# A change to a kernel

A Trainium2 kernel in raw Bass. Each change is traced through the code before it is run; then its result is given, and at the end why.

## The inputs

From the reference program:

~~~python
D_MODEL = 1024
BATCH = 1
SEQ = 256
DEPTH = 1
CHUNK = 64
N_MEM = 256
EPS = 1e-6
NEG_INF = -1e30
N_NORMS = 6
BRANCH_DIM = D_MODEL // 2
N_BRANCH = 3
HEAD_DIM = 64
A_Q_HEADS = BRANCH_DIM // HEAD_DIM
A_KV_HEADS = 2
A_GROUP = A_Q_HEADS // A_KV_HEADS
A_Q_DIM = A_Q_HEADS * HEAD_DIM
A_KV_DIM = A_KV_HEADS * HEAD_DIM
WINDOW = 128
WINDOW_CHUNKS = WINDOW // CHUNK
ATT_BLOCK = 128
SGU_CHUNK = 128
SGU_GROUPS = 4
SGU_DIM = BRANCH_DIM
SGU_GROUP_DIM = SGU_DIM // SGU_GROUPS
POOL_WINDOWS = (2, 4, 8, 16)
POOL_GROUPS = 4
POOL_DIM = BRANCH_DIM
POOL_GROUP_DIM = POOL_DIM // POOL_GROUPS
IN_SIZES = (A_Q_DIM, A_KV_DIM, A_KV_DIM, SGU_DIM, SGU_DIM, POOL_DIM, N_BRANCH * D_MODEL)
IN_DIM = A_Q_DIM + 2 * A_KV_DIM + 2 * SGU_DIM + POOL_DIM + N_BRANCH * D_MODEL
MEM_HEADS = 4
MEM_HEAD_DIM = 128
MEM_DIM = MEM_HEADS * MEM_HEAD_DIM
D_FF = 4 * D_MODEL
DEPTH_2 = 2
N_A = DEPTH_2 // 2
N_B = DEPTH_2 - N_A
N_HEADS = D_MODEL // HEAD_DIM
N_META = 16
BLOCK = 128
CONV_WIDTH = 3
def setup_inputs(seed=0):
    out = dict(first_inputs(seed))
    for name, value in second_inputs(seed + 1).items():
        if name != "x":
            out[name + "_2"] = value
    return out
def setup_inputs(seed=0):
    import zlib
    import numpy as np
    out = dict(_drawn_inputs(seed))
    spreads = {}
    factors = {'attn_sinks': 8.0,
     'norm_mix_g_2': 5.196,
     'norm_ffn_g_2': 4.959,
     'ffn_conv_b_2': 8.0,
     'rw_w1_2': 8.0,
     'rw_w2_2': 8.0,
     'rw_a0_2': 4.356,
     'rw_a1_2': 4.645,
     'rw_a2_2': 4.725,
     'rw_lnx_g_2': 64.0,
     'rw_lnx_b_2': 64.0,
     'kv_norm_g_2': 26.658,
     'final_norm_g_2': 8.082}
    for name, (base, spread) in spreads.items():
        noise = np.random.default_rng([zlib.crc32(name.encode()), seed]).standard_normal(out[name].shape)
        drawn = base * np.exp(spread * noise) if base else spread * noise
        out[name] = __import__('jax').numpy.asarray(drawn.astype(out[name].dtype))
    for name, factor in factors.items():
        out[name] = (out[name] * factor).astype(out[name].dtype)
    return out
~~~

## The kernel

This version passes the check below. Parts that the changes do not touch are left out, as marked.

~~~python
from contextlib import ExitStack
from dataclasses import dataclass
import numpy as np
import concourse.bass as bass
from concourse import mybir
ALU = mybir.AluOpType
ACT = mybir.ActivationFunctionType
F32 = mybir.dt.float32
AX_X = mybir.AxisListType.X
P = 128
D = 1024
KT = D // P
S = 256
META = 16
L = S + META
RING = 8
BLK = 8 * P
# ... lines 18 to 20 left out
GB = 4
# ... lines 22 to 24 left out
F2 = 2816 // P
# ... lines 26 to 32 left out
FIRST = {}
_n = 0
for _name, _count in STREAM:
    FIRST[_name] = _n
    _n += _count
N_BLOCKS = _n
COLS = {}
# ... lines 40 to 44 left out
    COLS[_name] = _n
    _n += _count
N_COLS = _n
# ... lines 48 to 50 left out
def shape_constants():
# ... lines 52 to 73 left out
    back = np.zeros((P, KT, P))
# ... lines 75 to 84 left out
    at, n = {}, 0
    for k, v in parts.items():
        at[k] = (n, n + v.shape[1])
# ... lines 88 to 90 left out
N_CONSTS = CONST_AT["stick_mask"][0]
class Chain:
    def __init__(self, eng, sem):
        self.eng, self.sem, self.n, self.loop = eng, sem, 0, None
    def __call__(self, ins):
        ins.then_inc(self.sem, 1)
# ... lines 97 to 103 left out
class Marks:
    def __init__(self, sem, names):
        self.sem, self.names, self.next = sem, names.split(), 0
    def reach(self, ins, name):
        assert self.names[self.next % len(self.names)] == name, (self.names[self.next], name)
        self.next += 1
        ins.then_inc(self.sem, 1)
    def wait(self, eng, name, it=None):
        n = self.names.index(name) + 1
        eng.wait_ge(self.sem, n if it is None else it * len(self.names) + n)
class Steps:
    def __init__(self, sem, steps):
        self.sem, self.at, n = sem, {}, 0
        for step in steps.split():
            name, count = step.split(":")
            self.at[name], n = n, n + int(count)
    def wait(self, eng, name, n=1):
        eng.wait_ge(self.sem, self.at[name] + n)
@dataclass
class Seven:
    first: int
    t: int
    groups: list
    banks: tuple
    place: dict
    i0: int
    n: int
    off: int
    own: bool
    chained: tuple = ()
    chain0: int = 0
    order: tuple = (1, 6, 7, 4, 5, 2, 3)
    marks: tuple = (6, 4, 2)
    pair0: int = 0
    group0: int = 0
    sums0: int = 0
    def block(self, i, g=0):
        return self.first + 2 * (len(self.groups) * i + g)
    def pair(self, i):
        return self.pair0 + self.nth(i)
    def group(self, i, g):
        return self.group0 + len(self.groups) * self.nth(i) + g
    def pairs(self):
        return self.chained or range(self.i0, self.n)
    def nth(self, i):
        return self.chained.index(i) if self.chained else i - self.i0
    def two_before(self, i):
        return (self.chained[self.nth(i) - 2] if self.nth(i) >= 2 else -1) if self.chained else i - 2
    def turn(self, i):
        return self.nth(i) % 2 if self.chained else i % 2
    def taken(self, i):
        return self.off + 2 * (self.two_before(i) + 1)
class Space:
    def __init__(self, tensor, width):
        self.t, self.width, self.at = tensor, width, 0
# ... lines 159 to 170 left out
def program(nc, stream, x_t, mem_t, meta_t, cols_d, consts_d, sinks_d, ws_t, b_sp, w_pool,
            w1_d, a1_d, g1_d, w2_d, a2_d, g2_d, out_t):
    with ExitStack() as ctx:
        def sem(name):
            return ctx.enter_context(nc.semaphore(name))
        ring = ctx.enter_context(nc.sbuf_tensor("ring", [P, RING, BLK], F32))
        consts = ctx.enter_context(nc.sbuf_tensor("consts", [P, N_CONSTS], F32))
        cols = ctx.enter_context(nc.sbuf_tensor("cols", [P, N_COLS], F32))
        res = ctx.enter_context(nc.sbuf_tensor("res", [P, KT, L], F32))
        small = ctx.enter_context(nc.sbuf_tensor("small", [P, 64], F32))
        rs = ctx.enter_context(nc.sbuf_tensor("rs", [P, L], F32))
        width = (212863 // 4) - (RING * BLK + N_CONSTS + N_COLS + KT * L + 64 + L) - 16
        width -= width % 8
        arena = ctx.enter_context(nc.sbuf_tensor("arena", [P, width], F32))
        ps = ctx.enter_context(nc.psum_tensor("ps", [P, 8, 512], F32))
# ... lines 186 to 193 left out
        def over(a, n):
            return a.unsqueeze(1).to_broadcast([P, n, a.shape[1]])
# ... lines 196 to 251 left out
        used = sem("blocks_used")
# ... lines 253 to 259 left out
        sqd, summed, rooted, normed = sem("squared"), sem("summed"), sem("rooted"), sem("normed")
# ... lines 261 to 277 left out
        stored = sem("stored")
        NORM = {n: i + 1 for i, n in enumerate(
            ["mem", "in", "sgu", "out", "hm", "ym", "hf", "yf",
             "r1", "f1", "kv", "f2", "fin"])}
        T2 = L // 2
        K0 = META - 4
        L2 = L - K0
        def tokens(name):
            return slice(K0 if name in ("sb_q", "sb_o", "ffb_up", "ffb_down", "ffb") else 0, L)
        def compact(buf):
            n = buf.shape[1]
            return buf.rearrange("p n t -> p (n t)")[:, 0:n * L2].rearrange("p (n t) -> p n t", n=n)
        EVEN_FIRST, EVEN_MARKS = (1, 5, 2, 3, 6, 7, 4), (5, 2, 6)
        SPLIT = {1: (0, 0), 6: (0, 1), 7: (1, 0), 4: (1, 1), 5: (2, 0), 2: (2, 1), 3: (3, 0)}
        WIDE = {7: (0, 0), 5: (0, 1), 4: (1, 0), 3: (1, 1), 1: (2, 0), 6: (2, 1), 2: (2, 2)}
        WIDE_UP = {7: (0, 0), 5: (0, 1), 4: (0, 2), 3: (0, 3), 6: (1, 0), 2: (1, 1), 1: (2, 0)}
# ... lines 294 to 300 stand in the diff
        SEVEN, n_pairs, n_groups, n_sums = {}, 0, 0, 0
        for name, y, sums in (("gate", Seven(FIRST["in"] + 6, P, [4], (2, 0), TIGHT, 0, IN_PAIRS, 0, True), 1),
                              ("out", Seven(FIRST["out"], P, [4], (0, 2), TIGHT, 0, 4, GB, True, order=EVEN_FIRST,
                                            marks=EVEN_MARKS), 2),
                              ("mem_k", Seven(FIRST["mem_kv"], P, [4], (4, 6), TIGHT, 0, 2, GB, False, order=EVEN_FIRST,
                                              marks=EVEN_MARKS), 0),
                              ("upq", Seven(FIRST["up"], P, [4], (3, 0), WIDE_UP, UH // 2, FF // 2, -UH, True), 1),
                              ("down", Seven(FIRST["down"], P, [4] * 4, (4, 0), SPLIT, 0, 4, 0, True), 4),
                              ("rw_k", Seven(FIRST["rw_k"], T2, [4], (0, 4), WIDE, 0, 4, GB, True), 1),
                              ("rw_o", Seven(FIRST["rw_o"], T2, [4], (0, 4), SPLIT, 1, 4, GB, True), 1),
                              ("ffa_up", Seven(FIRST["ffa_up"], T2, [4], (0, 4), CHAIN, 1, F2, GB, True, CHAINED), 2),
                              ("ffa_down", Seven(FIRST["ffa_down"], T2, [4, 4, 3], (4, 0), SPLIT, 0, 4, 0, True), 6),
                              ("sb_k", Seven(FIRST["sb_k"], T2, [4], (4, 0), WIDE, 1, 4, GB, True), 1),
                              ("sb_q", Seven(FIRST["sb_v"], L2 // 2, [4], (4, 0), WIDE, 0, 4, GB, False), 2),
                              ("sb_o", Seven(FIRST["sb_o"], L2 // 2, [4], (0, 4), SPLIT, 1, 4, GB, True), 1),
                              ("ffb_up", Seven(FIRST["ffb_up"], L2 // 2, [4], (0, 4), CHAIN, 1, F2, GB, True, CHAINED, len(CHAINED)), 2),
                              ("ffb_down", Seven(FIRST["ffb_down"], L2 // 2, [4, 4, 3], (4, 0), SPLIT, 0, 4, 0, True), 6)):
            y.pair0, y.group0, y.sums0 = n_pairs, n_groups, n_sums
            SEVEN[name] = y
            n_pairs, n_groups = n_pairs + len(y.pairs()), n_groups + len(y.groups) * len(y.pairs())
            n_sums += sums
        def product_at(y, i, p, more=1):
# ... lines 323 to 327 left out
        products, w_summed, p1_kept, x_summed = sem("products"), sem("weights_summed"), sem("p1_kept"), sem("x_summed")
# ... lines 329 to 331 left out
        two = Space(arena, width)
# ... lines 333 to 343 left out
        two.at = 4 * KT * L
        twa, twa_back, tg1_first, tg0 = two.take(L), two.take(L), two.take(L), s16b
        two.at = lora_at
# ... lines 347 to 354 left out
        two.at = lora_at
# ... lines 356 to 370 left out
        two.at = lora_at + KT * (64 + 64 + 160) + 4 * D + 4 * KT * L
        en = two.take(KT, L)
        dec = two.take(KT, NC)
        two.at = chunk_at
        gram = [two.take(KT, 2, 2 * CH) for _ in range(NC)]
        gram = gram[2:] + gram[:2]
        low = [two.take(KT, 2, CH) for _ in range(2)]
        uv = [two.take(KT, 2, CH) for _ in range(2)]
        rhs_ = two.take(2, KT // 2 * CH)
        states = [two.take(KT, CH) for _ in range(2)]
        tmt = [two.take(KT * CH) for _ in range(NC)]
        two.at = lw_at
        tm = [two.take(KT * CH) for _ in range(2)]
        ysb = [two.take(KT * CH) for _ in range(2)]
        assert two.at <= lw_at + KT * L
        three = Space(arena, width)
        hf = three.take(KT, L)
        sqb = three.take(KT, L)
        cu = three.take(4, L)
        act2 = three.take(F2, L)
# ... lines 391 to 396 stand in the diff
        at += 3 * F2 // 2 * (L // 2)
        WSUM["ffn"] = [arena[:, at + 2048 * n:at + 2048 * (n + 1)].rearrange("p (n k m) -> p n k m", n=4, k=4)
                       for n in range(2)]
        assert at + 4096 <= KT * L * 7 + 4 * L + F2 * L
        act2_at = KT * L * 2 + 4 * L
        act2_4 = arena[:, act2_at:act2_at + F2 * L].rearrange("p (k b t) -> p k b t", k=F2 // 2, b=2)
        at = KT * L * 7 + 4 * L + F2 * L
        QUADS["ffn"] = [arena[:, at + 2 * L * n:at + 2 * L * (n + 1)].rearrange("p (n t) -> p n t", n=4)
                        for n in range(2)]
        uu_of, cu_of, act2_of = [{"ffa": x, "ffb": compact(x)} for x in (uu, cu, act2)]
        SRC = {"down": act_up4, "ffa_down": act2_4,
# ... lines 408 to 410 left out
        at = three.at
# ... lines 412 to 468 left out
        four.at = KT * L
# ... lines 470 to 473 left out
        assert four.at <= KT * L * 2 + 4 * L + F2 * L
        ZC = [0, L2, L2 + L - P]
# ... lines 476 to 481 left out
        for name in ("upq", "rw_r", "rw_k", "rw_v", "lora", "exp_kk", "exp_rk", "rw_o", "ffa_up", "ffa_down",
                     "sb_k", "sb_v", "sb_q", "sb_o", "ffb_up", "ffb_down"):
            ev[name] = sem("ev_" + name)
        ld_l = sem("ld_lora")
        mixed, mix_part, gated = sem("mixed"), sem("mixed_slices"), sem("gated")
        lora_mm, head_mm = sem("lora_mm"), sem("head_mm")
# ... lines 488 to 494 stand in the diff
        y_dve = Steps(sem("y_dve"), "gated_a:4 gated_b:1")
        TA, TB = META + CH * (NC - 2), CH
        PART_A, PART_B = slice(0, TA), slice(TA, L)
# ... lines 498 to 500 left out
        assert head_at + 2 * P <= width
# ... lines 502 to 537 left out
        ffc, ffs, ffm = sem("conv_tap"), sem("conv_silu"), sem("conv_product")
        res_sq, res_scaled, sq_added = sem("res_squared"), sem("res_scaled"), sem("squares_added")
        conv_done = sem("conv_summed")
        hq_scaled, final = sem("queries_scaled"), sem("final_slices")
        k_z, k_vt, k_vk, k_soft, k_zr, k_l1, k_l, k_sfx, k_arg, k_w, k_o, k_od = [
# ... lines 543 to 561 stand in the diff
                if i < 3:
                    pe.wait_ge(sq_part, i + 1)
                else:
                    pe.wait_ge(sqd, 4)
# ... lines 566 to 576 left out
            pool2.wait(pe, "wa_scaled")
# ... lines 578 to 584 left out
            pe.wait_ge(rooted, 9)
# ... lines 586 to 636 left out
            pool2.wait(pe, "g2_filled")
# ... lines 638 to 697 left out
            def total_of(i, bank):
                pe.wait_ge(sq_added, i + 1)
                at = slice(K0 if i >= 2 else 0, L)
                mm(gps(bank, L - at.start), const("mean"), sqb[:, 0, at], True, False)
                if i == 3:
                    pe.wait_ge(res_sq, 8 * i + 7)
                    mm(gps(bank, L - at.start), const("mean"), sqb[:, 6, at], False, False)
                pe.wait_ge(res_sq, 8 * i + 8)
                mm(gps(bank, L - at.start), const("mean"), sqb[:, 7, at], False, True).then_inc(summed, 1)
            def ffn(name, i, before):
                up, down = name + "_up", name + "_down"
                pe.sem_inc(ev[up], GB)
                pe.wait_ge(ev[before], GB + 6)
                for m in range(F2):
                    if m in CHAINED:
                        if m == 3:
                            pe.wait_ge(rooted, 10 + i)
                        seven_products(pe, mm, up, only=m)
                        continue
                    for s in (2 * m, 2 * m + 1):
# ... lines 718 to 721 left out
                        elif m:
                            pe.wait_ge(ev[up], GB + s - (3 if m - 1 in CHAINED else 1))
                        for k in range(KT):
                            if s == 0:
                                pe.wait_ge(res_scaled, 8 * i + k + 1)
                            at = tokens(name)
                            last = mm(gps(3 + 4 * (s % 2), L - at.start), ring[:, b % RING, k * P:(k + 1) * P],
                                      hf[:, k, at], k == 0, k == KT - 1)
                        last.then_inc(used, 1)
                        if s == 0:
                            total_of(i, 4)
                pe.wait_ge(ev[up], GB + 2 * F2 - 2)
                seven_products(pe, mm, down, lambda: pe.wait_ge(ev[up], GB + 2 * F2))
            ffn("ffa", 0, "rw_o")
            pe.wait_ge(ev["ffa_up"], GB + 2 * F2)
            pe.sem_inc(ev["sb_k"], GB)
            pe.wait_ge(ev["ffa_down"], 6)
            tiles("sb_k", FIRST["sb_k"], 2, hf, L, bank0=4, norm=lambda k: pe.wait_ge(res_scaled, 8 + k + 1),
                  after=lambda: total_of(1, 7))
# ... lines 741 to 751 left out
            tiles("sb_o", FIRST["sb_o"], 2, compact(oT), L2)
            seven_products(pe, mm, "sb_o")
            ffn("ffb", 2, "sb_o")
            total_of(3, 4)
        def seven_products(pe, mm, name, second=None, only=None, within=None, ahead=None):
            y = SEVEN[name]
            scaled = bool(y.chained) and only >= SCALED_FROM
            b11, b12, b21, b22 = x_quarters(name, scaled)
            t1, t2, t3, t4 = x_summed_quarters(name, scaled)
            x_of = {1: b11, 2: b21, 3: b22, 4: t4, 5: t1, 6: t2, 7: t3}
            order_of = CHAIN_ORDER if y.chained else y.order
            lead, end = [{y.place[p][0]: p for p in order} for order in (order_of[::-1], order_of)]
            if scaled and only == SCALED_FROM:
                pe.wait_ge(x_summed, y.sums0 + 3)
            for i in y.pairs() if only is None else (only,):
                if y.taken(i) > 0:
                    pe.wait_ge(ev[name], y.taken(i))
                if second and i == y.i0 + 1:
                    second()
                for g, n in enumerate(y.groups):
# ... lines 772 to 779 left out
                    if i == y.i0 and not ahead:
                        pe.wait_ge(x_summed, y.sums0 + {"down": g + 1, "ffa_down": 2 * g + 2, "ffb_down": 2 * g + 2,
# ... lines 782 to 809 left out
        def keep_first_product(act, name, i):
            y = SEVEN[name]
            act.wait_ge(products, 3 * y.pair(i) + (3 if y.place[2][0] == y.place[1][0] and not y.chained else 1))
# ... lines 813 to 815 left out
        def keep_fifth_product(act, name, i):
            y = SEVEN[name]
            act.wait_ge(products, 3 * y.pair(i) + 2)
            nc.scalar.copy(QUADS[name][y.turn(i)][:, 3, 0:y.t], product_at(y, i, 5)).then_inc(partial_kept, 1)
        def keep_partial_sum(act, name, i, n):
            y = SEVEN[name]
            if n == 2:
                act.wait_ge(products, 3 * y.pair(i) + 3)
            else:
                act.wait_ge(used, y.block(i + 1))
            nc.scalar.copy(QUADS[name][y.turn(i)][:, n - 1, 0:y.t], product_at(y, i, 1)).then_inc(partial_kept, 1)
# ... lines 827 to 843 left out
        def x_sums(link, tt, name, at=slice(None), scaled=False, count=True):
            b11, b12, b21, b22 = [x[:, at, :] for x in x_quarters(name, scaled)]
            t1, t2, t3, t4 = [x[:, at, :] for x in x_summed_quarters(name, scaled)]
            link(tt(t1, b12, b11, ALU.subtract))
            link(tt(t2, b22, t1, ALU.subtract))
            tt(t3, b22, b12, ALU.subtract)
            last = tt(t4, b21, t2, ALU.subtract)
            if count:
                last.then_inc(x_summed, 1)
        def seven_vector(dve, tt, name, quads, then=None, ready=1):
# ... lines 854 to 863 left out
        def chunk_tensor(pe, mm, value):
# ... lines 865 to 878 left out
            def grams(c):
                for hq in range(2):
                    if c == 0 and hq == 0:
                        pe.wait_ge(scan_fed, 1)
                    if c:
                        pe.wait_ge(gram_masked, 4 * (c - 1) + 2 * hq + 2)
# ... lines 885 to 1187 left out
        def second_scalar(act, link, f, root):
# ... lines 1189 to 1209 left out
            def lora_kept(j, bank):
                act.wait_ge(lora_mm, j + 1)
                if j < 16:
                    n = j // 2
                    ins = f((bb if j % 2 else lw)[:, n, :], gps(bank), ACT.Sigmoid, bias=col("a0" if j % 2 else "w0", n))
                else:
                    ins = cp(gg[:, j - 16, :], gps(bank))
                ins.then_inc(ev["lora"], 1)
# ... lines 1218 to 1222 left out
            for i in range(4):
                if i == 3:
# ... lines 1225 to 1227 left out
                    f(en, cum, ACT.Exp, scale=-1.0).then_inc(decays_up, 1)
# ... lines 1229 to 1266 left out
            ffn_scalar(act, f, root, "ffb", 1, 12)
            nc.scalar.preload_act_table_set("natural_log_exp_and_others")
            residual_scalar(act, f, "ffb_down", ("fin_g", 0), seven=0)
            root(4, slice(0, L2), which=13)
        def residual_scalar(act, f, name, gain, seven):
            for j in range(KT):
                if j % 2 == 0 and j >= 2 * seven:
                    keep_first_product(act, name, j // 2)
                act.wait_ge(ev[name], SEVEN[name].off + j + 1)
                at = tokens(name)
                f(sqb[:, j, at], res[:, j, at], ACT.Square).then_inc(res_sq, 1)
                f(hf[:, j, at], res[:, j, at], ACT.Copy, scale=col(gain[0], gain[1] + j)).then_inc(res_scaled, 1)
        def ffn_scalar(act, f, root, name, layer, which):
            root(4, slice(0, L - tokens(name).start), which=which)
            uu, cu = uu_of[name], cu_of[name]
# ... lines 1282 to 1302 stand in the diff
                if c < NC - 1:
                    act.wait_ge(turned, 2 * c + 1)
                    if c >= 2:
                        act.wait_ge(p_ready, c - 1)
                    for n in range(2):
                        src = ps[:, 6 + n, :].rearrange("p (q a j) -> p q a j", q=KT // 2, a=2)
                        dst = low[c % 2][:, 4 * n:4 * n + 4, :, :]
                        if c:
                            ins = cp(dst, src)
                        else:
                            ins = f(dst, src, ACT.Copy, scale=const("meta_rows")[:, 0:1])
                        ins.then_inc(low_copied, 1)
# ... lines 1315 to 1320 left out
            def keep(c, m=1):
                li = LEVELS.index(m) + 1 if m > 1 else 0
                act.wait_ge(u_ready[c % 2], past(c, 1) + li + 1)
                part = (lambda x: x) if c else first_half
                cp(part(tm[c % 2]), part(ps[:, 2 * (c % 2), :])).then_inc(t_kept[c % 2], 1)
# ... lines 1326 to 1343 left out
            def inverse(name, bank, part, t):
                y_pe.wait(act, "sum_" + name)
                link(f(s16a[:, part], ps[:, bank, 0:t], ACT.Ln, bias=gn_eps_c, scale=1.0 / 64))
                f(s16a[:, part], s16a[:, part], ACT.Exp, scale=-0.5).then_inc(y_act.sem, 1)
# ... lines 1348 to 1398 left out
        def stick_scalar(act, f, t):
            if t < KT:
# ... lines 1401 to 1406 left out
                f(e, e, ACT.Exp, scale=-1.0).then_inc(k_soft, 1)
# ... lines 1408 to 1412 left out
        def second_vector(dve, link, v, tt, stt, ts, inverse_root, take):
# ... lines 1414 to 1471 left out
            for q in range(KT):
                ins = v.tensor_tensor_scan(cum[:, q, :], const("scan"), lw[:, q, :], 0.0, ALU.mult, ALU.add)
# ... lines 1474 to 1520 left out
            def gate(name, src, part, ns):
                tt(kkn[:, ns, part], src, gg[:, ns, part], ALU.mult).then_inc(y_dve.sem, 1)
# ... lines 1523 to 1549 left out
            def quads_to_res(name, i, which, queries=False):
# ... lines 1551 to 1556 left out
                def add_squares(j):
                    dve.wait_ge(res_sq, 8 * which + j)
# ... lines 1559 to 1589 left out
            def quads_scaled(name, i, dst):
# ... lines 1591 to 1603 left out
                tt(dst, dst, over(rs[:, at], 2), ALU.mult).then_inc(ev[name], 2)
# ... lines 1605 to 1625 left out
            dve.wait_ge(res_scaled, 8 * 1)
# ... lines 1627 to 1631 left out
            dve.wait_ge(res_scaled, 8 * 2)
            x_sums(link, tt, "sb_k")
            inverse_root(11)
            for j in range(2):
                dve.wait_ge(used, FIRST["sb_k"] + j + 1)
                tt(kT[:, j, :], gps(4 + j), rs[:, 0:L], ALU.mult).then_inc(ev["sb_k"], 1)
# ... lines 1638 to 1645 left out
            for t in range(KT + 2):
                stick_vector(dve, t, tt, stt, ts, cpv)
            dve.wait_ge(k_od, KT)
            x_sums(link, tt, "sb_o")
# ... lines 1650 to 1652 left out
            weight_sums(dve, tt, "ffb_up", 1, 0)
            dve.wait_ge(res_scaled, 8 * 3)
            x_sums(link, tt, "ffb_up")
            inverse_root(12)
            ffn_vector(dve, link, tt, stt, "ffb", 1, quads_chained)
# ... lines 1658 to 1672 stand in the diff
                else:
                    for s in (2 * m, 2 * m + 1):
                        dve.wait_ge(used, b + s + 1)
                        tt(uu[:, s % 4, :], gps(3 + 4 * (s % 2), width), rs[:, 0:width], ALU.mult).then_inc(ev[up], 1)
                if m + 2 in CHAINED:
                    weight_sums(dve, tt, up, m + 2, 0)
                if m == 2:
                    for j in range(4):
                        last = tt(hf_scaled[name][:, 2 * j:2 * j + 2, :], hf[:, 2 * j:2 * j + 2, tokens(name)],
                                  over(rs[:, 0:width], 2), ALU.mult)
                    link(last)
                if m == 4:
# ... lines 1685 to 1707 stand in the diff
            ident = over(const("ident64"), KT)
            def blocks_of_row(x):
                return x.rearrange("p (q j) -> p q j", q=KT)
            def grams(c):
                for hq in range(2):
                    dve.wait_ge(gram_ready, 2 * c + hq + 1)
                    for p in range(2):
                        tt(gram[c][:, 4 * hq:4 * hq + 4, p, :],
                           ps[:, 4 + 2 * hq + p, :].rearrange("p (q j) -> p q j", q=4),
                           over(const("causal" if c else "causal0"), 4), ALU.mult).then_inc(gram_masked, 1)
# ... lines 1718 to 1840 left out
        def stick_vector(dve, t, tt, stt, ts, cpv):
# ... lines 1842 to 1851 left out
            if t >= 2:
                dve.wait_ge(k_o, t - 1)
                cpv(compact(oT)[:, t - 2, :], ps[:, 6, 0:L2]).then_inc(k_od, 1)
            if t < KT:
                dve.wait_ge(used, value_block(t) + 1)
                tt(vT[:, t, :], ps[:, 3 - t % 2, 0:L], rs[:, 0:L], ALU.mult).then_inc(ev["sb_v"], 1)
# ... lines 1858 to 1864 left out
            if t < KT:
                dve.wait_ge(k_soft, 3 * t + 3)
                dve.wait_ge(k_l1, t + 1)
                stt(out=ll[b], in0=ll[b], scalar=-1.0, in1=e, op0=ALU.mult, op1=ALU.subtract).then_inc(k_l, 1)
        block = ctx.enter_context(nc.Block())
        @block.sync
        def _(sp):
            gains = COLS["g_norm"] + 8
            sp.dma_start(cols[:, 0:gains], cols_d[:, 0:gains]).then_inc(ld_gains, 16)
            sp.dma_start(ring[:, 0, :], stream[0]).then_inc(landed[0], 16)
            sp.dma_start(merged[:, 6:8, :], x_t[:, 6:8, :]).then_inc(ld_x[3], 16)
            sp.dma_start(cols[:, gains:], cols_d[:, gains:]).then_inc(ld_cols, 16)
            for b in range(1, RING):
                sp.dma_start(ring[:, b, :], stream[b]).then_inc(landed[b], 16)
            def in_order(b0, b1):
                turns = (b1 - b0) // RING
                with sp.Fori(0, turns) as i:
                    for b in range(b0, b0 + RING):
                        sp.wait_ge(used, i * RING + (b - RING + 1))
                        sp.dma_start(ring[:, b % RING, :], stream[bass.ds(i * RING + b, 1)].rearrange(
                            "o p c -> p (o c)")).then_inc(landed[b % RING], 16)
                for b in range(b0 + turns * RING, b1):
                    sp.wait_ge(used, b - RING + 1)
                    sp.dma_start(ring[:, b % RING, :], stream[b]).then_inc(landed[b % RING], 16)
            def in_pairs(name):
                y = SEVEN[name]
                per = len(y.groups)
                for i in range(4):
                    for g in range(per):
                        for r in range(2):
                            b = y.block(i, g) + r
                            sp.wait_ge(used, b - RING + 1)
                            sp.dma_start(ring[:, b % RING, :], stream[y.first + per * (2 * i + r) + g]
                                         ).then_inc(landed[b % RING], 16)
            def queries_ahead_of_values():
                order = [FIRST[name] + j for name in ("sb_q", "sb_v") for j in range(KT)]
                for b, src in enumerate(order, FIRST["sb_v"]):
                    sp.wait_ge(used, b - RING + 1)
                    sp.dma_start(ring[:, b % RING, :], stream[src]).then_inc(landed[b % RING], 16)
# ... lines 1904 to 1915 left out
        def _(pe):
# ... lines 1917 to 1966 left out
            for i in range(IN_PAIRS):
# ... lines 1968 to 1974 left out
                if i == 3:
                    pe.wait_ge(rooted, 2)
# ... lines 1977 to 1997 left out
            pe.wait_ge(rooted, 3)
# ... lines 1999 to 2026 left out
            def values(c, k, probs, first, last):
                for kv in range(2):
                    r = slice(64 * kv, 64 * kv + 64)
                    ins = mm(ps[r, 6 + c, :], vtok[:, k, r], probs[:, 4 * kv:4 * kv + 4, :], first, last)
# ... lines 2031 to 2058 left out
            def out_ready(p):
                if p == 1:
                    pe.wait_ge(merged_done, 1)
                elif p == 5:
                    pe.wait_ge(x_summed, SEVEN["out"].sums0 + 1)
                elif p == 2:
                    pe.wait_ge(merged_done, 2)
                elif p == 6:
                    pe.wait_ge(x_summed, SEVEN["out"].sums0 + 2)
# ... lines 2068 to 2079 left out
            pe.wait_ge(rooted, 4)
# ... lines 2081 to 2104 left out
            pe.wait_ge(rooted, 5)
# ... lines 2106 to 2173 left out
            def total_hf():
                pe.wait_ge(rooted, 7)
# ... lines 2176 to 2193 left out
                    last = mm(ps[:, 6, 0:S], const("mean"), sq[:, k, :], k == 0, k == KT - 1)
                return last
            for i in range(4):
# ... lines 2197 to 2203 stand in the diff
        def _(act):
            link = Chain(act, act_chain)
            f = nc.scalar.activation
            def root(bank, at, scale=1.0, which=0):
                act.wait_ge(summed, which)
                link(f(rs[:, at], ps[:, bank, 0:at.stop - at.start], ACT.Ln, bias=eps_c, scale=scale))
                f(rs[:, at], rs[:, at], ACT.Exp, scale=-0.5).then_inc(rooted, 1)
# ... lines 2211 to 2226 left out
            for j in range(4, 6):
                act.wait_ge(used, b + j + 1)
                f(qkv[:, j, :], ps[:, j % GB, 0:S], ACT.Copy).then_inc(ev["qkvs"], 1)
# ... lines 2230 to 2268 left out
            for g in range(4):
                last = f(yc[:, g, :], ps[:, 2 + g // 2, (g % 2) * S:(g % 2 + 1) * S], ACT.Copy,
                         scale=col("pool_scale", g))
# ... lines 2272 to 2277 left out
            def squares_of_y(j0, j1):
                for j in range(j0, j1):
                    if j % 2 == 0:
                        keep_first_product(act, "down", j // 2)
                    act.wait_ge(ev["down"], j + 1)
# ... lines 2283 to 2289 left out
            def squares_of_out(i):
                act.wait_ge(ev["out"], GB + 2 * i + 2)
                for j in (2 * i, 2 * i + 1):
                    square(sq[:, j, :], y1[:, j, :])
                    tail_act.wait(act, "out", 2 * j + 1)
                    f(y1[:, j, :], y1[:, j, :], ACT.Copy, scale=col("g_norm", 8 + j)).then_inc(tail_act.sem, 1)
# ... lines 2296 to 2302 left out
            for i in range(4):
                tail_dve.wait(act, "res_out", i + 1)
                for k in (2 * i, 2 * i + 1):
                    f(h[:, k, :], xr[:, k, :], ACT.Copy, scale=col("g_norm", 16 + k)).then_inc(tail_act.sem, 1)
# ... lines 2307 to 2310 left out
            for e in range(8):
                act.wait_ge(mm_m, e // 4 + 1)
                ins = f(msc[:, e, :], ps[:, 4 + e // 2, (e % 2) * 256:(e % 2) * 256 + 256], ACT.Exp,
                        bias=small[:, 16 + e:17 + e], scale=128 ** -0.5, accum_out=small[:, 24 + e:25 + e])
                ins.then_inc(mm_p, 1)
# ... lines 2316 to 2332 left out
            def scaled_hf(hh):
                for k in range(KT):
                    tail_dve.wait(act, ("res_ym0", "res_ym1")[hh], k // 4 + 1)
                    f(h[:, k, HALVES[hh]], xr[:, k, HALVES[hh]], ACT.Copy,
                      scale=col("g_norm", 32 + k)).then_inc(tail_act.sem, 1)
# ... lines 2338 to 2356 left out
            for i in range(UH // 2, FF // 2):
                keep_first_product(act, "upq", i)
                if i == UH // 2 + 1:
                    tail_pe.wait(act, "hf_summed")
                    link(f(rs2, ps[:, 7, 0:S], ACT.Ln, bias=eps_c))
                    f(rs2, rs2, ACT.Exp, scale=-1.0).then_inc(tail_act.sem, 1)
# ... lines 2363 to 2372 left out
        def _(dve):
            link = Chain(dve, dve_chain)
            v = nc.vector
            tt, stt, ts = v.tensor_tensor, v.scalar_tensor_tensor, v.tensor_scalar
            def inverse_root(which):
                dve.wait_ge(rooted, which)
# ... lines 2379 to 2393 left out
            for i in range(1, 4):
                tail_act.wait(dve, "x_squared", i + 1)
                ins = tt(sq[:, 0:2, :], sq[:, 0:2, :], sq[:, 2 * i:2 * i + 2, :], ALU.add)
                if i < 3:
                    link(ins)
                else:
                    ins.then_inc(arms_dve.sem, 1)
# ... lines 2401 to 2403 left out
            for i in range(4):
                c = slice(2 * i, 2 * i + 2)
                tt(h[:, c, :], hu[:, c, :], over(rs[:, 0:S], 2), ALU.mult).then_inc(norm_part if i < 3 else normed, 1)
# ... lines 2407 to 2410 left out
            for j in range(4):
                dve.wait_ge(used, FIRST["in"] + j + 1)
                tt(qkv[:, j, :], ps[:, 4 + j, 0:S], rs[:, 0:S], ALU.mult).then_inc(ev["qfirst"], 1)
# ... lines 2414 to 2491 left out
            for c in range(2):
                part = yb[:, :, c * P:(c + 1) * P]
# ... lines 2494 to 2496 left out
                ins = tt(part, part, su[:, :, c * P:(c + 1) * P], ALU.mult)
# ... lines 2498 to 2502 left out
            for at, u in enumerate(ARMS):
# ... lines 2504 to 2511 left out
                else:
                    tt(tmp[:, br, :], g, src, ALU.mult).then_inc(ev["branch"], 1)
                    dve.wait_ge(ev["branch"], GB + at + 1)
                    ins = tt(merged[:, n, :], merged[:, n, :], tmp[:, br, :], ALU.add)
                    if at in (20, 23):
                        ins.then_inc(merged_done, 1)
# ... lines 2518 to 2528 left out
                elif at == 20:
# ... lines 2530 to 2532 left out
                    tt(t1, b12, b11, ALU.subtract).then_inc(x_summed, 1)
            dve.wait_ge(x_summed, SEVEN["out"].sums0 + 1)
# ... lines 2535 to 2537 left out
            tt(t4, b21, t2, ALU.subtract).then_inc(x_summed, 1)
# ... lines 2539 to 2582 left out
            for j in range(4):
                tail_pe.wait(dve, "queries", j + 1)
                tt(qm[:, j, :], ps[:, j, 0:S], rs[:, 0:S], ALU.mult).then_inc(ev["mem_q"], 1)
# ... lines 2586 to 2592 left out
            for c in range(2):
# ... lines 2594 to 2596 left out
                part = msc[:, 4 * c:4 * c + 4, :]
                tt(part, part, tot.unsqueeze(2).to_broadcast([P, 4, 2 * P]), ALU.mult).then_inc(mm_n, 1)
# ... lines 2599 to 2616 left out
            def residual_ym(hh):
                r = rs[:, HALVES[hh]]
                tail_act.wait(dve, ("ym_scaled0", "ym_scaled1")[hh])
                dve.wait_ge(rooted, 6 + hh)
# ... lines 2621 to 2642 left out
            def quads_squared(i):
# ... lines 2644 to 2656 left out
                stt(out=dst, in0=quarters, scalar=0.0, in1=quarters, op0=ALU.max, op1=ALU.mult).then_inc(up_sq, 1)
# ... lines 2658 to 2691 left out
        def _(pool):
# ... lines 2693 to 2695 left out
            for n in (4, 2, 1):
                ins = g.tensor_tensor(y1[:, 0:n, :], y1[:, 0:n, :], y1[:, n:2 * n, :], ALU.add)
                if n > 1:
                    link(ins)
                else:
                    ins.then_inc(mem_added, 1)
# ... lines 2702 to 2709 left out
            for k in range(4):
# ... lines 2711 to 2713 left out
                ins = g.tensor_tensor(pcp[:, k, META:L], src[:, k, META:L], pcp[:, k, META:L], ALU.subtract)
                if k < 3:
                    link(ins)
                else:
                    ins.then_inc(pl_w, 1)
            pool.wait_ge(ld_l, 16 * 7)
            pool.wait_ge(ev["down"], 2)
# ... lines 2721 to 2723 left out
            for n, which in enumerate((1, 4)):
                at = COLS["rw_mix"] + 8 * which
                back, now = small[:, 16 + 16 * n:24 + 16 * n], small[:, 24 + 16 * n:32 + 16 * n]
                link(g.tensor_tensor(back, gain, cols[:, at:at + KT], ALU.mult))
                link(g.tensor_tensor(now, gain, back, ALU.subtract))
            for n in range(2):
                half = slice(64 * n, 64 * n + 64)
                back, now = [small[:, 16 + 16 * n + x:24 + 16 * n + x].unsqueeze(2).to_broadcast([P, KT, 64])
                             for x in (0, 8)]
                link(g.tensor_tensor(wa_back[:, :, half], wa_now[:, :, half], back, ALU.mult))
                ins = g.tensor_tensor(wa_now[:, :, half], wa_now[:, :, half], now, ALU.mult)
                if n == 0:
                    link(ins)
                else:
                    pool2.reach(ins, "wa_scaled")
# ... lines 2739 to 2747 stand in the diff
    b = w.reshape(kt, P, n // P, P).transpose(2, 1, 0, 3)
    return b.reshape(n // P, P, kt * P)
def deep_blocks(w, per):
# ... lines 2751 to 2759 left out
def kernel(**a):
# ... lines 2761 to 2772 left out
    both = lambda w: w.reshape(*w.shape[:-1], 2, F2, P).swapaxes(-3, -2).reshape(w.shape)
# ... lines 2774 to 2787 left out
    cols = np.concatenate(columns(
# ... lines 2789 to 2793 left out
    ins = {
# ... lines 2795 to 2806 left out
    out = nc.dram_tensor("out_t", (P, KT, S), F32, kind="ExternalOutput").ap()
# ... lines 2808 to 2811 left out
~~~

## The check

Each version is built for the chip and then run in the instruction-level simulator with its race detector on. The run must end, and the outputs must be finite and agree with the reference within bounds. A version can fail by a data race, a semaphore race, a deadlock, NaN or inf, wrong values, a read of memory that it has not written, or a refusal by the build. The simulator fills memory that was never written with NaN and refuses most reads of bytes that still belong to an earlier tile. The race detector takes semaphore waits and drains, with what follows from them, as order. Queue order serves between TensorE's matmuls and transposes, except in the row-tile case below; on another engine it does not order a compute instruction's write after an earlier compute instruction's read, whatever the distance. It also counts as data races, when nothing orders them, two engines on one PSUM bank and 32-partition quadrant, reads included; two matmuls from different row tiles of one tiling mode into one bank and quadrant; and two Pool instructions in which different Q7 cores both read or both write the same 16 partitions, the cores being counted from each operand's start partition. A wait on an engine's compute instruction covers its earlier compute instructions. Most reads of SBUF or PSUM bytes last written under another tensor's name are refused, padding included.

## Change 1, to the kernel above

~~~diff
--- before.py
+++ after.py
@@ -294,7 +294,7 @@
         CHAIN_ORDER = (4, 1, 5, 2, 6, 3, 7)
         CHAIN = {2: (0, 0), 5: (1, 0), 3: (1, 0), 4: (2, 0), 1: (2, 1), 6: (2, 1), 7: (2, 1)}
         SCALED_FROM = 6
-        CHAINED = (1, 3, 5) + tuple(range(SCALED_FROM, F2))
+        CHAINED = (1, 3) + tuple(range(4, F2))
         TIGHT = {7: (0, 0), 5: (0, 1), 4: (0, 2), 3: (0, 3), 6: (1, 0), 2: (1, 1), 1: (1, 2)}
         ARM_PAIRS, GATES = 6, 12
         IN_PAIRS = ARM_PAIRS + GATES
@@ -391,6 +391,7 @@
         hq = three.take(KT, L)
         kT, vT, qT, oT = [three.take(KT, L) for _ in range(4)]
         uu = three.take(4, L)
+        taps = hq.rearrange("p (b x s) t -> p b x s t", b=2, x=2)
         at = KT * L * 3 + 4 * L + F2 * L
         XSUM["ffn"] = [arena[:, at + n * F2 // 2 * (L // 2):at + (n + 1) * F2 // 2 * (L // 2)].rearrange(
             "p (k t) -> p k t", k=F2 // 2) for n in range(3)]
@@ -488,7 +489,7 @@
         pe2 = Marks(sem("time_mix_pe"), "wa heads_turned g1_parts g1 kk_sum")
         act2m = Marks(sem("time_mix_act"), "tw heads_kept g1_parts_kept tg tg1 tg1_moved kk_squared kk_root")
         dve2 = Marks(sem("time_mix_dve"), "wa_summed rk kk_floor kkn")
-        pool2 = Marks(sem("time_mix_pool"), "heads_scaled wa_scaled g2_filled final_tiles")
+        pool2 = Marks(sem("time_mix_pool"), "heads_scaled wa_scaled g2_filled")
         y1_sq, hn_raw = sem("y1_squared"), sem("hn_raw")
         y_pe = Steps(sem("y_pe"), "centred_a:4 sum_a:1 spread_a:2 centred_b:1 sum_b:1 spread_b:1")
         y_act = Steps(sem("y_act"), "squared_a:4 inv_a:1 squared_b:1 inv_b:1")
@@ -543,19 +544,10 @@
             sem("stick_" + x) for x in ("z vt vk soft zr l1 l sfx arg w o od").split()]
         def gps(n, w=L):
             return ps[:, n, 0:w]
-        def final_part(tt, n):
-            part = hf[:, n, META:L]
-            return tt(part, part, over(rs[:, META - K0:L2], n.stop - n.start), ALU.mult)
         def second_sync(sp):
-            def store(n):
-                sp.dma_start(out_t[:, n, :], hf[:, n, META:L]).then_inc(stored, 16)
-            for i in range(2):
+            for i in range(4):
                 sp.wait_ge(final, i + 1)
-                store(slice(3 + 2 * i, 5 + 2 * i))
-            pool2.wait(sp, "final_tiles")
-            store(slice(0, 3))
-            sp.wait_ge(final, 3)
-            store(slice(7, 8))
+                sp.dma_start(out_t[:, 2 * i:2 * i + 2, :], hf[:, 2 * i:2 * i + 2, META:L]).then_inc(stored, 16)
             sp.wait_ge(stored, 16 * 4)
         def second_tensor(pe, mm, tiles, total):
             def squares_at(i):
@@ -1282,21 +1274,32 @@
             wc = COLS["conv_w"] + layer * 3 * 2 * F2 + 2 * 2 * F2
             bc = COLS["conv_b"] + layer * 2 * F2
             m0 = layer * (2 + F2)
+            width = L - tokens(name).start
+            def tap(m, s, back):
+                w = wc - back * 2 * F2 + s
+                f(taps[:, m % 2, 2 - back, s % 2, back:width], uu[:, s % 4, 0:width - back], ACT.Copy,
+                  scale=cols[:, w:w + 1]).then_inc(ffc, 1)
             for m in range(F2):
-                if m + 1 in CHAINED:
+                chained = m + 1 in CHAINED
+                if chained:
                     keep_first_product(act, name + "_up", m + 1)
-                    keep_fifth_product(act, name + "_up", m + 1)
                 for s in (2 * m, 2 * m + 1):
                     act.wait_ge(ev[name + "_up"], GB + s + 1)
                     act.wait_ge(ffm, m0 + m + 1)
                     f(cu[:, s % 4, :], uu[:, s % 4, :], ACT.Identity, scale=cols[:, wc + s:wc + s + 1],
                       bias=cols[:, bc + s:bc + s + 1]).then_inc(ffc, 1)
-                if m + 1 in CHAINED:
+                if chained:
+                    keep_fifth_product(act, name + "_up", m + 1)
+                tap(m, 2 * m, 1)
+                tap(m, 2 * m + 1, 1)
+                if chained:
                     keep_partial_sum(act, name + "_up", m + 1, 2)
-                act.wait_ge(conv_done, layer * 2 * F2 + 2 * m + 1)
+                tap(m, 2 * m, 2)
+                tap(m, 2 * m + 1, 2)
+                if chained:
+                    keep_partial_sum(act, name + "_up", m + 1, 3)
+                act.wait_ge(conv_done, layer * 2 * F2 + 2 * m + 2)
                 f(cu[:, (2 * m) % 4, :], cu[:, (2 * m) % 4, :], ACT.Silu).then_inc(ffs, 1)
-                if m + 1 in CHAINED:
-                    keep_partial_sum(act, name + "_up", m + 1, 3)
         def chunk_scalar(act, link, last_value):
             f, cp = nc.scalar.activation, nc.scalar.copy
             def turn(c):
@@ -1658,15 +1661,22 @@
             seven_vector(dve, tt, "ffb_down", lambda i: quads_to_res("ffb_down", i, 3), ready=2)
             inverse_root(13)
             dve.wait_ge(res_scaled, 8 * 4)
-            for n in (slice(3, 5), slice(5, 7), slice(7, 8)):
-                final_part(tt, n).then_inc(final, 1)
+            for i in range(4):
+                part = hf[:, 2 * i:2 * i + 2, META:L]
+                tt(part, part, over(rs[:, META - K0:L2], 2), ALU.mult).then_inc(final, 1)
         def ffn_vector(dve, link, tt, stt, name, layer, quads_chained):
             b = FIRST[name + "_up"]
             width = L - tokens(name).start
             uu, cu, act2 = uu_of[name], cu_of[name], act2_of[name]
-            wc = COLS["conv_w"] + layer * 3 * 2 * F2
             dve.sem_inc(ffm, 2)
             up, down = name + "_up", name + "_down"
+            def gated_pair(m):
+                dve.wait_ge(conv_done, layer * 2 * F2 + 2 * m + 2)
+                dve.wait_ge(ffs, layer * F2 + m + 1)
+                tt(act2[:, m, :], cu[:, (2 * m) % 4, :], cu[:, (2 * m + 1) % 4, :], ALU.mult).then_inc(ffm, 1)
+                if m % 2:
+                    dve.wait_ge(ffm, layer * (2 + F2) + 2 + m + 1)
+                    x_sums(link, tt, down, slice(m // 2, m // 2 + 1), count=m % 4 == 3 or m == F2 - 1)
             for m in range(F2):
                 if m in CHAINED:
                     quads_chained(up, m, uu[:, (2 * m) % 4:(2 * m) % 4 + 2, :])
@@ -1685,23 +1695,17 @@
                     x_sums(link, tt, up, scaled=True)
                 if m >= F2 - 2:
                     weight_sums(dve, tt, down, 0, m - F2 + 2)
-                for s in (2 * m, 2 * m + 1):
-                    dve.wait_ge(ffc, layer * 2 * F2 + s + 1)
-                    for back, tap in ((1, 1), (2, 0)):
-                        at = wc + tap * 2 * F2 + s
-                        c = cu[:, s % 4, back:width]
-                        ins = stt(out=c, in0=uu[:, s % 4, 0:width - back], scalar=cols[:, at:at + 1], in1=c, op0=ALU.mult,
-                                  op1=ALU.add)
-                        if back == 1:
-                            link(ins)
-                        else:
-                            ins.then_inc(conv_done, 1)
-                dve.wait_ge(conv_done, layer * 2 * F2 + 2 * m + 2)
-                dve.wait_ge(ffs, layer * F2 + m + 1)
-                tt(act2[:, m, :], cu[:, (2 * m) % 4, :], cu[:, (2 * m + 1) % 4, :], ALU.mult).then_inc(ffm, 1)
-                if m % 2:
-                    dve.wait_ge(ffm, layer * (2 + F2) + 2 + m + 1)
-                    x_sums(link, tt, down, slice(m // 2, m // 2 + 1), count=m % 4 == 3 or m == F2 - 1)
+                if m:
+                    gated_pair(m - 1)
+                for back, made in ((1, 4), (2, 6)):
+                    dve.wait_ge(ffc, 6 * (layer * F2 + m) + made)
+                    c = cu[:, (2 * m) % 4:(2 * m) % 4 + 2, back:width]
+                    ins = tt(c, c, taps[:, m % 2, 2 - back, :, back:width], ALU.add)
+                    if back == 1:
+                        link(ins)
+                    else:
+                        ins.then_inc(conv_done, 2)
+            gated_pair(F2 - 1)
         def chunk_vector(dve, link, v, tt, cpv, gate_a, bonus):
             def blocks(bank):
                 return ps[:, bank, :].rearrange("p (q j) -> p q j", q=KT)
@@ -2197,7 +2201,7 @@
                 seven_products(pe, mm, "down", lambda: pe.wait_ge(ev["upq"], FF - UH), only=i,
                                within=(lambda: total_yf(range(2))) if i == 3 else None)
             total_yf(range(6, 8)).then_inc(summed, 1)
-            for _ in range(8):
+            for _ in range(6):
                 mm(ps[:, 7, L:512], const("ones"), consts[:, 0:512 - L])
             second_tensor(pe, mm, tiles, total)
         @block.scalar
@@ -2739,9 +2743,6 @@
             pool2.wait(pool, "wa_scaled")
             link(g.memset(g2t[32:64, :], 0.0))
             pool2.reach(g.memset(g2t[64:P, :], 0.0), "g2_filled")
-            pool.wait_ge(rooted, 13)
-            pool.wait_ge(res_scaled, 8 * 3 + 3)
-            pool2.reach(final_part(g.tensor_tensor, slice(0, 3)), "final_tiles")
 def blocks_of(w):
     k, n = w.shape
     kt = k // P
~~~

### Trace

1. Hunks in order.
 - `CHAINED` goes from (1,3,5,6..21) to (1,3,4,5,..21); with F2 = 22 that is 19 pairs becoming 20. It feeds `nth`, `turn`, `taken`, `pair`, and so the PSUM banks.
 - `taps` is a new view of `hq`: [P, 2, 2, 2, L].
 - `pool2` loses the name `final_tiles`.
 - `final_part` goes; `second_sync` stores four pairs of tiles on `final`.
 - `ffn_scalar` gains `tap`, with six `ffc` increments per m, and moves the partial keeps.
 - The final multiply is all on Vector, four increments of `final`.
 - `ffn_vector` adds the taps from `taps`, and delays `gated_pair` by one m.
 - Eight filler matmuls into bank 7 become six.
 - Pool loses its final part.

2. Final tiles. Vector does 4 in-place multiplies after `inverse_root(13)` and `res_scaled` >= 32, each raising `final`. Sync waits 1, 2, 3, 4 and stores 0:2, 2:4, 4:6, 6:8. `stored` reaches 64 = 16 * 4. The Pool wait and its mark go together, and no printed line waits on `final_tiles`. This closes.

3. Filler matmuls: they carry no increment in the printed lines, so six instead of eight moves no count.

4. Tap weights. Scalar's `wc` already holds the offset 2*2*F2 (tap 2). `wc - back * 2 * F2 + s` gives tap 1 for back = 1 and tap 0 for back = 2, as the removed `((1, 1), (2, 0))` did. Shapes: the writer fills `[back:width]` of row s%2, and the reader takes both rows over `back:width`, so nothing unwritten is read. Scalar writes SBUF from SBUF and Vector adds two SBUF operands over all 128 partitions; both are legal.

5. Does `taps` overlap something live? `hq` starts at 2*KT*L + 4L + F2*L. XSUM and WSUM start one KT*L later, and act2 ends where `hq` begins. The home of `hf_scaled` is in left-out lines, so that overlap cannot be settled either way.

6. `ffc` counts. Per m: Identity 2, back 1 gives 4, back 2 gives 6. Vector waits `6 * (layer * F2 + m) + made`: m=0 gives 4 and 6; m=21 gives 130 and 132; layer 1 m=0 gives 136 and 138. They match Scalar's order.

7. Reuse of slots. Can Scalar overwrite `taps[m % 2]` early? It first waits `ffm` >= m0+m+1. With the 2 from `sem_inc`, that means pairs 0..m-2 are gated; `gated_pair(m-2)` follows a `conv_done` wait for m-2, so those adds have ended. `cu` is covered by the same wait. `uu` slot m%2 is rewritten by Vector at m, after its own wait for six `ffc` of m-2, which covers Scalar's tap reads.

8. Deadlock? Scalar at m holds its fifth and partial keeps for m+1 behind Identity(m), which needs `ev` of m. Vector's quads of m need keeps that Scalar made at m-1. Then `gated_pair(m-1)` needs Silu(m-1), done before Scalar's m, and the adds need `ffc` of m, issued before Scalar's last keep. PE pair m+1 needs `taken`, satisfied by quads of m-1 at the latest. The first trip (m=0) and the last (`gated_pair(21)` after the loop) fit, and no cycle shows.

9. `x_summed` order. Formerly: unscaled up (+1), down at m=3 (+2), scaled up at m=4 (+3). Now the scaled sums in iteration 4 come second and `gated_pair(3)` third. PE's pair 6 waits `y.sums0 + 3`, which still covers the scaled sums. For down, g=0 needs up's base + 4, reached at `gated_pair(7)`; g=1 reaches 6 at 15. The counts hold.

10. Turns and banks, by hand. `turn` is `nth(i) % 2`, banks (0, 4), CHAIN places 0..2.
 - Pair 1: nth 0, banks 0-2. Pair 3: nth 1, banks 4-6. Pair 4: nth 2, banks 0-2, `taken` = GB+4, so pair 1 is evacuated. Pair 5: nth 3, banks 4-6, `taken` = GB+8, so pair 3 is evacuated.
 - Middle, pair 12: nth 10, banks 0-2, after pair 10 (nth 8). This is sound.
 - Last: 21 was nth 18, turn 0, banks 0-2. Now it is nth 19, turn 1, banks 4-6, and pair 20 moves to banks 0-2.

11. Who uses these banks next? In `ffn`: `pe.wait_ge(ev[up], GB + 2 * F2 - 2)` and then `seven_products(pe, mm, down, lambda: pe.wait_ge(ev[up], GB + 2 * F2))`. The down entry has banks (4, 0) and no chain, so its pair 0 has turn 0 and starts at bank 4 (SPLIT places reach banks 4-7). GB+42 says that quads 0..20 are out; GB+44, for pair 21, is waited only in `second()`, at `i == y.i0 + 1`, that is pair 1. Before the change this fitted: pair 20 in banks 4-6, pair 21 in banks 0-2. Now pair 21 stands in 4-6 while down's pair 0 writes there.

12. Does another wait order it?
 - `taken(0)` for down is 0 + 2*(-2+1) = -2, so no wait.
 - The x wait for g=0 is reached at m=7.
 - The weight sums of down's group 0 are made by Vector at m=20, before `quads_chained` of 21; group 1's come after it.
 - Queue order on PE says nothing of Vector's read of bank 4.
 Could the left-out lines of `seven_products` hold a wait for pair 21? Then the explicit GB + 2*F2 wait for pair 1 would have had no purpose. Product 1 of down has SPLIT place (0, 0), bank 4, and CHAIN's product 2 has (0, 0), bank 4 as well, to be read for pair 21. PE may therefore write the bank and quadrants that Vector is still to read. The Trainium skill's PSUM page states that TensorE writing and VectorE reading one bank and quadrant at once is a collision, not arbitrated by the hardware.

13. Weighing. Taps, counts, gating and stores close. The parity flip of pair 21 leaves PE's first down products unordered with the evacuation of pair 21, in ffa and again in ffb. It can also overwrite values, but the detector should name the unordered access first. The forecast is a data race on PSUM banks 4-6 at the start of `ffa_down`.

Verdict before the run: it fails with a data race (chance of passing: 7 in 100).

### Result

The version failed with a data race.

~~~text
PsumBankConflict: PSUM bank conflict (core 0): DVE READ(ps) and the earlier PE WRITE(ps) both use PSUM bank 4, partitions 0-31, and nothing orders them: the earlier instruction is PE instruction #4548 and engine DVE is only synchronized with PE instructions through #4546.
Prior Instruction I-6197 :  PE Matmult out=[dt.float32@ps_set+2048:[[4096, 128], [1, 136]]] in=[dt.float32@arena_set+5984:[[38696, 128], [1, 136]], dt.float32@ring_set+3328:[[8192, 128], [1, 128]]] start_tensor_calc=False stop_tensor_calc=False tile_size=(128, 128) tile_position=(0, 0) 
Current Instruction I-12878 : DVE TensorTensor wait:S[blocks_used]>=218 out=[dt.float32@arena_set+23120:[[38696, 128], [1, 272]]] in=[dt.float32@arena_set+32384:[[38696, 128], [1, 272]], dt.float32@ps_set+2048:[[4096, 128], [512, 2], [1, 136]]] op=AluOpType.add 
~~~

## Trying a fix

Steps 11 and 12 found this. `blocks_used` >= 218 is pair 21's sum in `ffa_up` (174 + 44); Vector's add reads bank 4, covered through PE #4546, while #4548 is already down's matmul on `act2`. Down's first pair must await `GB + 2 * F2`.

~~~diff
--- before.py
+++ after.py
@@ -723,5 +723,5 @@
                         if s == 0:
                             total_of(i, 4)
-                pe.wait_ge(ev[up], GB + 2 * F2 - 2)
+                pe.wait_ge(ev[up], GB + 2 * F2)
                 seven_products(pe, mm, down, lambda: pe.wait_ge(ev[up], GB + 2 * F2))
             ffn("ffa", 0, "rw_o")
~~~

The new count includes pair 21's two evacuated rows, so banks 4 to 6 are free before either layer's down products. Vector forms pair 21 before the group 1 weight sums and needs no down product for it, so no cycle shows. No count or space changes. The remaining risk lies in `ffb`, the later reuse of `hq` and the final stores, which the first fault may have hidden. Chance of passing: 80 in 100.

The patched version passed the check.

The pass confirms that the missing wait was the fault; on a chip the patched version was not run. It cures the fault in both layers, since `ffn` serves `ffa` and `ffb`. It gives up the overlap of down's pair 0 with pair 21's evacuation, and leaves the `second` wait redundant. The 174 in the cause rests on the left-out `STREAM` lines.

## Why change 1 failed

The rule, from the Trainium skill's PSUM page and the check: TensorE and VectorE may not meet unordered on one bank and quadrant.

Before the change, pair 21 stood in banks 0-2. Down's pair 0 started in bank 4, which the `GB + 2 * F2 - 2` wait had freed, and the `second` wait came before pair 1 took banks 0-3.

On a chip this can raise `PSUM_COLLISION` and lose values; not run.

The trace in hindsight. Steps 10 to 12 decided it, and their recounts hold: nth 19 against 18, and GB+42 against GB+44. The m=7 in step 12 is the pair: `gated_pair(7)` now runs in Vector's iteration 8, still ahead of pair 21.

Step 12 reasoned about left-out lines of `seven_products`; the message shows that no wait for pair 21 stands there ahead of down's first product. Step 5 left the place of `hf_scaled` open; the patched version leaves `taps` in `hq`, and the check raises nothing there. Step 8's absence of a cycle is borne out by the same pass. Step 13's repeat in ffb was not seen: the failing run was stopped in ffa, and the patched version has the wait in both.

To carry over. When a list whose index parity picks PSUM banks gains or loses an entry, find the banks of its last entry and check that the next phase's first write to those banks waits for that entry's evacuation.
